# A change to a kernel

A Trainium2 kernel in raw Bass. Each change is traced through the code before it is run; then its result is given, and at the end why.

## The inputs

From the reference program:

~~~python
D_MODEL = 1024
BATCH = 1
SEQ = 256
DEPTH = 2
D_POOL = D_MODEL // 2
POOL_WINDOWS = (2, 4, 8, 16)
N_POOL_GROUPS = len(POOL_WINDOWS)
POOL_GROUP = D_POOL // N_POOL_GROUPS
D_ATTN = D_MODEL // 2
HEAD_DIM = 64
N_HEADS = D_ATTN // HEAD_DIM
DILATED_PATTERNS = ((128, 1), (512, 4), (2048, 16))
Q_BLOCK = 128
D_IN = D_POOL + 3 * D_ATTN
D_FF = 2816
N_EXPERTS = 8
TOP_K = 2
D_FF_EXPERT = 3584
EPS = 1e-6
N_DENSE = (DEPTH + 1) // 2
N_MOE = DEPTH // 2
D_MIX = D_MODEL
N_HEADS_A = 4
N_HEADS_B = 4
N_HEADS_C = D_MIX // HEAD_DIM - N_HEADS_A - N_HEADS_B
ROPE_DIM = HEAD_DIM // 4
ROPE_THETA = 500000.0
MOBA_BLOCK = 256
MOBA_TOPK = 3
DSA_TOPK = 256
IDX_HEADS = 8
IDX_DIM = 64
N_MOD = 9
RMS_EPS = 1e-6
NEG = -1e30
D_IN_2 = sum(SPLIT_SIZES)
_drawn_inputs = setup_inputs
def setup_inputs(seed=0):
    out = dict(first_inputs(seed))
    for name, value in second_inputs(seed + 1).items():
        if name != "x":
            out[name + "_2"] = value
    return out
def setup_inputs(seed=0):
    import zlib
    import numpy as np
    out = dict(_drawn_inputs(seed))
    spreads = {}
    factors = {'b_ada_2': 2.671, 'norm_g_2': 2.771, 'qk_g_2': 8.0, 'out_g_2': 4.263}
    for name, (base, spread) in spreads.items():
        noise = np.random.default_rng([zlib.crc32(name.encode()), seed]).standard_normal(out[name].shape)
        drawn = base * np.exp(spread * noise) if base else spread * noise
        out[name] = __import__('jax').numpy.asarray(drawn.astype(out[name].dtype))
    for name, factor in factors.items():
        out[name] = (out[name] * factor).astype(out[name].dtype)
    return out
~~~

## The kernel

This version passes the check below. Parts that the changes do not touch are left out, as marked.

~~~python
from contextlib import ExitStack
import concourse.bass as bass
import numpy as np
from concourse import mybir
P = 128
T = 256
D = 1024
KB = D // P
TT = T // P
D_FF = 2816
D_FFX = 3584
NE = 8
IDX = 8
NS = 4
TILE = 3072
FB = TILE // KB // P
COLS = FB * P
HD = 64
N_MOD = 9
EPS = 1e-6
NEG = -1e30
TAKEN = -3e38
TOPK = min(256, T // 4)
MODB = N_MOD * KB
CAP = 112
PAIRS = [(b, min(2, 13 - b)) for b in (8, 10, 12, 0, 2, 4, 6)]
IN1_F, IN1_V = 4, (256, 256)
IN2_F, IN2_V = 7, (384, 384, 264)
IN1 = IN1_F + len(IN1_V)
IN2 = IN2_F + len(IN2_V)
IN_TILES = ([("f", i) for i in range(IN1_F)] + [("v", i) for i in range(len(IN1_V))],
            [("f", 0), ("f", 1), ("v", 0), ("f", 2), ("f", 3), ("f", 4), ("v", 1), ("f", 5), ("f", 6), ("v", 2)])
IN_COLS = IN1_V, IN2_V
# ... lines 34 to 40 stand in the diff
ADA_PER = 2 * MODB // 4
ADA_SLOTS = 4
ADA_FFN = (0, 2, 3, 4)
MOD_BATCH = {5: 1, 6: 2, 7: 2, 8: 3, 9: 4, 10: 4}
STREAM = [IN1, OUTP, FF, IN1, OUTP, NE * FX] + [FF, IN2, OUTP, FF] * 2
STARTS = [sum(STREAM[:i]) for i in range(len(STREAM) + 1)]
N_TILES = STARTS[-1]
IN_STAGE = (0, 3, 7, 11)
FFN_STAGE = (2, 5, 6, 9, 10, 13)
MOE_STAGE = 5
HEADS = {0: 0, 1: 2, 2: 3, 5: 6, 6: 7, 7: 9, 8: 10, 9: 11, 10: 13}
HEAD_AT = {n: i for i, n in enumerate(HEADS)}
SECOND_AT = {n: i for i, n in enumerate(n for n in HEADS if HEADS[n] in FFN_STAGE)}
CAT_FIRST = 4
FINAL_AT = 8
WARM = 24
FINAL_BANK = 3
NORM_AFTER = {0: 2, 2: 6, 3: 8, 4: 9}
SPLITS = [STARTS[i] - (STREAM[MOE_STAGE] if i > MOE_STAGE else 0) for i in range(len(STREAM) + 1)]
SPLIT_INPUTS = ["n0", "c0", "n1", "n2", "c1", "n5", "n6", "c2", "n7", "n8", "n9", "c3", "n10"]
# ... lines 61 to 67 stand in the diff
    CONST[_n] = (_at, _w)
    _at += _w
N_CONST = _at
VEC = {}
_at = 0
for _n, _w in (("norm_mix", 2 * KB), ("norm_ffn", 2 * KB), ("final", KB), ("cat_g", 2 * KB),
               ("norm_g", 6 * KB), ("out_g", 2 * KB), ("qk_g", 8), ("b_ada", 2 * MODB), ("eps", 1)):
    VEC[_n] = (_at, _w)
    _at += _w
N_VEC = _at
EPS_AT = VEC["eps"][0]
def build(nc, x_in, wstream, astream, crow, wpool, wrouter, vectors, consts, out):
    fp32 = mybir.dt.float32
    fp32r = mybir.dt.float32r
    ALU = mybir.AluOpType
    ACT = mybir.ActivationFunctionType
    AX = mybir.AxisListType.X
    ctx = ExitStack()
    with ctx:
        def sb(name, shape, dtype=fp32):
            return ctx.enter_context(nc.sbuf_tensor(name, shape, dtype))
        def sem(name):
            return ctx.enter_context(nc.semaphore(name))
# ... lines 91 to 94 left out
        hT = sb("hT", [P, KB, T])
        cat = hT
# ... lines 97 to 99 left out
        proj = sb("proj", [P, 21, T])
# ... lines 101 to 105 left out
        spare = proj[:, 0:6, :].rearrange("p k t -> p (k t)")
        st_l = [proj[:, 8:13, :].rearrange("p k t -> p (k t)")[:, j * (T + P):(j + 1) * (T + P)] for j in range(3)]
# ... lines 108 to 112 left out
        o_sq = sq[:, 0:2, :], proj[:, 6:8, :]
# ... lines 114 to 123 left out
        ytok = proj[:, 0:2 * NE, :].rearrange("p (t j k) c -> p t j (k c)", t=TT, j=2)
        diag, gate = proj[:, 2 * NE, :], proj[:, 2 * NE + 1, :]
# ... lines 126 to 129 left out
        zeros = branch[:, 0:D]
        ada_w = proj[:, 0:ADA_SLOTS * D // T, :].rearrange("p k t -> p (k t)").rearrange(
# ... lines 132 to 152 left out
        wp = proj[:, 16:20, :].rearrange("p (g h) (i f) -> p (g h i) f", g=4, i=2)
        wr = sb("wr", [P, KB, NE])
        def C(name):
            a, w = CONST[name]
            return cst[:, a:a + w]
# ... lines 158 to 160 left out
        ps = ctx.enter_context(nc.psum_tensor("ps", [P, 8, 512], fp32))
# ... lines 162 to 204 left out
        in_copied = sem("in_copied")
# ... lines 206 to 257 left out
        xturn_ready = sem("xturn_ready")
        xhid_hi = sem("xhid_hi")
        xhid_lo = sem("xhid_lo")
        xdown_done = sem("xdown_done")
        ye_ready = sem("ye_ready")
        ys_ready = sem("ys_ready")
        ys_added = sem("ys_added")
        gu_wide = sem("gu_wide")
        sg_wide = sem("sg_wide")
        raw_wide = sem("raw_wide")
        hid_wide = sem("hid_wide")
        diag_wide = sem("diag_wide")
        gate_wide = sem("gate_wide")
        y_added = sem("y_added")
        gate_copied = sem("gate_copied")
        hid_raw = sem("hid_raw")
        hid_top = sem("hid_top")
        mod_step = sem("mod_step")
        mod_done = sem("mod_done")
# ... lines 277 to 283 stand in the diff
        cos_ready = sem("cos_ready")
        rope_ready = sem("rope_ready")
        il_ready = sem("il_ready")
        ir_ready = sem("ir_ready")
        ir_used = sem("ir_used")
        zt_ready = sem("zt_ready")
        l_ready = sem("l_ready")
        sp_ready = sem("sp_ready")
        spm_ready = sem("spm_ready")
        af_ready = sem("af_ready")
        arg_ready = sem("arg_ready")
        a_exp = sem("a_exp")
        barred_ready = sem("barred_ready")
        co_ready = sem("co_ready")
        co_copied = sem("co_copied")
        chain = {e: sem(f"chain_{e}") for e in ("dve", "act", "pool")}
        counts = {"dve": 0, "act": 0, "pool": 0}
        def after(engine, name, instruction):
            counts[name] += 1
# ... lines 303 to 321 left out
        UNITS_BEFORE = [0]
        for m in range(4):
            UNITS_BEFORE.append(UNITS_BEFORE[-1] + sum(in_units(m)))
# ... lines 325 to 329 left out
        for tiles in IN_TILES:
            units = []
            for i, (kind, j) in enumerate(tiles):
# ... lines 333 to 339 left out
        def bank_free(m, n):
            if n >= (4 if m < 2 else 19):
                return UNITS_BEFORE[m] + n - 1
            return max(UNITS_BEFORE[m] + n - 3, 1)
# ... lines 344 to 346 left out
        def turned_p(u, i, kt):
            if u % 2 == 0:
                return pT[:, i, u % 4 // 2, :]
            return proj[:, i if u % 4 == 1 else (4, 5, 8, 9)[i], kt * P:(kt + 1) * P]
        def unit_tile(m, u):
            i, _, _, last = UNITS[m // 2][u]
            return SPLITS[IN_STAGE[m]] + i, last
        not_last = {}
        n_ready = 0
        for m in range(4):
            for u in range(sum(in_units(m))):
                n_ready += not unit_tile(m, u)[1]
                not_last[m, u] = n_ready
        def wait_unit(engine, m, u):
            i, last = unit_tile(m, u)
            if last:
                engine.wait_ge(split_used, i + 1)
            else:
                engine.wait_ge(in_ready, not_last[m, u])
        def stick_bank(h):
            return (2, 4)[h] if h < 2 else (1, 0, 2)[(h - 2) % 3]
        def after_bank(h):
            return (5, 7)[h % 2]
        def weigh_bank(pair):
# ... lines 371 to 376 stand in the diff
            if HEADS[n] in FFN_STAGE:
                return slice(half * D, (half + 1) * D)
            cut = UP if n else TILE // 2
            return slice(half * cut, cut + half * (TILE - cut))
        def norm_at(n):
            return n - (n > 4)
        def head_half(n, k):
            if HEADS[n] not in FFN_STAGE and n:
                return {0: 0, UP // COLS: 1}.get(k)
            return {0: 0, KB // 2: 1}.get(k)
        Y_COUNT = {}
        done = 0
        for stage in Y_STAGE:
            if stage == MOE_STAGE:
                continue
            for k in range(KB):
                last = k == KB - 1 or (stage not in FFN_STAGE and k % FB == FB - 1)
                done += not last
                Y_COUNT[stage, k] = (last, SPLITS[stage + 1] if stage in FFN_STAGE
# ... lines 396 to 398 left out
        def _(sp):
# ... lines 400 to 417 left out
            for dst, src in ((cst[:, :], consts), (wp[:, :, :], wpool), (wr[:, :, :], wrouter)):
                sp.dma_start(dst, src).then_inc(consts_loaded, 16)
# ... lines 420 to 436 left out
        def _(pool):
# ... lines 438 to 459 left out
                        pool.wait_ge(ada_used, r * ADA_SLOTS + (at + i - ADA_SLOTS + 1))
                        pool.dma_start(ada_w[:, i, :], astream[bass.ds(r * ADA_SLOTS + (at + i), 1), :, :]
                                       .rearrange("a p n -> p (a n)")).then_inc(ada_in[i], 16)
            def windows(m):
                pool.wait_ge(in_copied, UNITS_BEFORE[m] + 8)
                if m == 0:
                    pool.wait_ge(consts_loaded, 16 * 3)
                src = upad
                for i, step in enumerate((1, 2, 4, 8)):
                    dst = win[i % 2]
                    after(pool, "pool", nc.gpsimd.tensor_tensor(
                        dst[:, i:4, 16:16 + T], src[:, i:4, 16:16 + T],
                        src[:, i:4, 16 - step:16 - step + T], ALU.add))
                    after(pool, "pool", nc.gpsimd.tensor_scalar(
                        sq[:, i, 16:T], dst[:, i, 32:16 + T], 0.5 / step, None, ALU.mult))
                    after(pool, "pool", nc.gpsimd.tensor_tensor(
                        sq[:, i, 0:16], dst[:, i, 16:32], C("invcnt")[:, i * 16:(i + 1) * 16], ALU.mult))
                    src = dst
# ... lines 478 to 489 stand in the diff
                    pool.wait_ge(sp_ready, n + h + 1)
                    nc.gpsimd.tensor_tensor(st_d[:, h % 4, 0, :], st_d[:, h % 4, 0, :],
                                            C("strict"), ALU.mult).then_inc(spm_ready, 1)
                    nc.gpsimd.tensor_tensor(st_d[:, h % 4, 1, :], st_d[:, h % 4, 1, :],
                                            C("barred"), ALU.add).then_inc(barred_ready, 1)
            def zero_slots():
                nc.gpsimd.memset(zeros, 0.0).then_inc(zero_set, 1)
                pool.wait_ge(zero_set, 1)
                for e in range(1, NE):
                    pool.dma_start(slot_rows[e * CAP:(e + 1) * CAP, :], zeros[0:CAP, :]).then_inc(zero_rows, 16)
                pool.dma_start(slot_out[(NE - 1) * CAP:NE * CAP, :], zeros[0:CAP, :]).then_inc(zero_rows, 16)
            def zero_outputs():
                pool.wait_ge(zero_rows, 16 * NE)
                pool.dma_start(slot_out[0:(NE - 1) * CAP, :], slot_rows[CAP:NE * CAP, :]).then_inc(zero_outs, 16)
            def token_rows():
                pool.wait_ge(slots_ready, 2)
                pool.wait_ge(ht_copied, 4)
                pool.wait_ge(zero_outs, 16)
# ... lines 508 to 554 left out
        def _(act):
# ... lines 556 to 568 left out
            def inverse_root(dst, log, squares, eps, scale=1.0):
                after(act, "act", nc.scalar.activation(log, squares, ACT.Ln, scale=scale, bias=eps))
                return nc.scalar.activation(dst, log, ACT.Exp, scale=-0.5)
            def norm(n):
# ... lines 573 to 595 left out
                if n == 3:
                    act.wait_ge(both_squares, 1)
                    after(act, "act", nc.scalar.activation(both[:, KB:2 * KB], both[:, 0:KB], ACT.Ln))
# ... lines 599 to 604 left out
                if n < 3:
                    split_input(f"n{n}", hT, h_ready, KB * n)
                elif n >= 5:
                    for k in range(KB):
# ... lines 609 to 615 left out
                        if n == 5:
                            nc.scalar.activation(hT[:, k, :], xT[:, k, :], ACT.Square).then_inc(final_sq, 1)
# ... lines 618 to 629 left out
            def split_input(name, src, ready, before):
                for k in range(KB):
                    act.wait_ge(ready, before + k + 1)
                    nc.scalar.activation(a_hi[:, k, :], src[:, k, :], ACT.Copy).then_inc(ah_ready, 1)
# ... lines 634 to 652 left out
            def in_copies(m, first=0, end=None):
                stage = IN_STAGE[m]
                for n, (i, kind, at, last) in list(enumerate(UNITS[m // 2]))[first:end]:
                    bank = unit_bank(m, n)
                    wait_unit(act, m, n)
                    if kind == "v":
                        cols, (v, tt) = IN_COLS[m // 2], at
                        a, b = sum(cols[:v]), sum(cols[:v + 1])
                        nc.scalar.activation(vtok[:, tt, a:b], ps[:, bank, 0:b - a], ACT.Copy)\
                            .then_inc(in_copied, 1)
                    else:
                        if m < 2 and 4 <= at < 8:
                            dst, scale = upad[:, at - 4, 16:16 + T], 1.0
                        else:
                            isq = at in (0, 1, 8, 9) if m < 2 else (13 <= F_ORDER[at] < 17)
                            dst = proj[:, QKV_DST[at] if m < 2 else F_ORDER[at], :]
                            scale = HD ** -0.5 if isq else 1.0
                        nc.scalar.activation(dst, ps[:, bank, 0:T], ACT.Copy, scale=scale).then_inc(in_copied, 1)
                    if last:
                        if i + 2 < STREAM[stage]:
# ... lines 673 to 678 stand in the diff
                for g in range(2):
                    dst = hT[:, 4 * g:4 * g + 4, :]
                    act.wait_ge(qss_ready, 2 * (m - 2) + g + 1)
                    inverse_root(dst, dst, ps[:, 4 + 2 * g:6 + 2 * g, :].rearrange("p b (h t) -> p (b h) t", h=2),
                                 V("eps")).then_inc(root_ready, 1)
            def relus(m, jobs):
                for i in jobs:
                    nk, at = P * (i // 8 + 1), 16 * (m - 2) + i
                    act.wait_ge(il_ready, at + 1)
                    if at >= 8:
                        act.wait_ge(ir_used, at - 7)
                    nc.scalar.activation(relu_l[:, i % 8, 0:nk], ps[:, index_bank(i), 0:nk], ACT.Relu)\
                        .then_inc(ir_ready, 1)
            def exps(u):
                nk, at = P * (u % 2 + 1), 16 * (u % 2)
                act.wait_ge(max_ready, u + 1)
                for h in range(4):
                    nc.scalar.activation(sm2[u % 2][:, h, 0:nk], sm2[u % 2][:, h, 0:nk], ACT.Exp,
# ... lines 697 to 707 left out
            def copy_turned(u):
                act.wait_ge(pt_ready, u + 1)
                if u >= 8:
                    tt = u % 2
                    act.wait_ge(o_ready, u)
                    dst = pT[:, :, 0:tt + 1, :]
                    src = ps[:, 6:8, :].rearrange("p b (h k t) -> p (b h) k t", h=2, k=TT)[:, :, 0:tt + 1, :]
                elif u % 2 == 0:
                    dst = pT[:, :, u % 4 // 2, :]
                    src = ps[:, 2:4, :].rearrange("p b (h k t) -> p (b h) k t", h=2, k=TT)[:, :, 0, :]
                else:
                    dst = proj[:, 0:4, :].rearrange("p (a b) t -> p a b t", a=2) if u % 4 == 1 else \
                        proj[:, 4:12, :].rearrange("p (a b) t -> p a b t", a=2)[:, :, 0:2, :]
                    src = ps[:, 2:4, :].rearrange("p a (b t) -> p a b t", b=2)
                nc.scalar.activation(dst, src, ACT.Copy).then_inc(pt_copied, 1)
            def pair_squares(m, b):
                act.wait_ge(o_copied, 4 * m + b - 2)
                nc.scalar.activation(proj[:, 12:14, :] if b == 4 else sq[:, 0:2, :], cat[:, b:b + 2, :],
# ... lines 726 to 734 left out
            def first_root(m):
                act.wait_ge(css_ready, 2 * m + 1)
                inverse_root(proj[:, 14, :], proj[:, 14, :], SS[:, 0:T], V("eps"), 1.0 / 512).then_inc(cat_root, 1)
            def second_root(m):
                act.wait_ge(css_ready, 2 * m + 2)
                inverse_root(proj[:, 15, :], proj[:, 15, :], ps[:, 7, 0:T], V("eps"), 1.0 / 512).then_inc(cat_root, 1)
            def o_root(m, j):
                dst = o_root_of(j)
                act.wait_ge(o_sums, 6 * (m - 2) + j + 1)
                inverse_root(dst, dst, ps[:, 6, 0:dst.shape[1] * T].rearrange("p (b t) -> p b t", t=T), V("eps"))\
# ... lines 745 to 787 left out
            def log_term(m, h):
# ... lines 789 to 793 left out
                term = st_l[n % 4]
                after(act, "act", nc.scalar.activation(term, z, ACT.Abs))
                after(act, "act", nc.scalar.activation(term, term, ACT.Exp, scale=-1.0))
                nc.scalar.activation(term, term, ACT.Ln, bias=1.0).then_inc(l_ready, 1)
# ... lines 798 to 1030 left out
        def _(dve):
# ... lines 1032 to 1039 left out
            def norm(n):
# ... lines 1041 to 1059 left out
                def scaled(k):
                    if n < 4:
                        g = V("norm_ffn" if n % 2 else "norm_mix", (n // 2) * KB + k)
                        nc.vector.scalar_tensor_tensor(hT[:, k, :], xT[:, k, :], g, norm_s[:, 1, :],
# ... lines 1064 to 1068 left out
                def rest(k):
# ... lines 1070 to 1076 left out
                    else:
                        dve.wait_ge(h_ready, KB * n + k + 1)
                        nc.vector.tensor_tensor(a_lo[:, k, :], hT[:, k, :], a_hi[:, k, :],
# ... lines 1080 to 1139 left out
            def divided(u):
                nk, buf, at = P * (u % 2 + 1), sm2[u % 2], 16 * (u % 2)
                dve.wait_ge(exp_ready, 4 * (u + 1))
                after(dve, "dve", nc.vector.reciprocal(small[:, at + 8:at + 12], small[:, at + 4:at + 8]))
# ... lines 1144 to 1146 left out
            def cat_scaled(m, p):
                k = p
                if m < 2:
                    g, by = V("cat_g", m * KB + k), proj[:, 14 + k // 4, :]
# ... lines 1151 to 1176 left out
            def mixer1(m):
                u, stage = 4 * m, IN_STAGE[m]
                first = CAT_FIRST
                masks = [C(f"lmult{i}") for i in range(2)]
# ... lines 1181 to 1193 left out
                for p in range(first):
                    cat_scaled(m, p)
                lo_outproj(m, 0, 1)
                divided(u + 3)
                for p in range(first):
                    cat_rest(m, p)
                for h in range(2):
                    lo_outproj(m, 1, h)
                cat_norm(m)
            def mixer2(m):
                l = m - 2
                tiles = STREAM[IN_STAGE[m]]
                def qk_scaled(blocks):
                    for b in blocks:
                        dve.wait_ge(root_ready, 2 * l + b // 4 + 1)
                        nc.vector.scalar_tensor_tensor(proj[:, b, :], proj[:, b, :],
                                                       qkg[:, 4 * l + b // 2:4 * l + b // 2 + 1],
                                                       hT[:, b, :], ALU.mult, ALU.mult).then_inc(qk_ready, 1)
# ... lines 1212 to 1223 stand in the diff
                        .then_inc(rope_ready, 1)
                def indexed(i):
                    n, tt = 16 * l + i, i // 8
                    nk = P * (tt + 1)
                    dve.wait_ge(ir_ready, n + 1)
                    if i % 8 == 0:
                        so_far = C(f"cmask{tt}")
                    else:
                        so_far = select[tt][:, 0:nk]
                        dve.wait_ge(ir_used, n)
                    nc.vector.scalar_tensor_tensor(select[tt][:, 0:nk], relu_l[:, i % 8, 0:nk],
                                                   vtok[:, tt, i % 8:i % 8 + 1], so_far,
                                                   ALU.mult, ALU.add).then_inc(ir_used, 1)
                def take_eight(i):
                    dve.wait_ge(ir_used, 16 * l + 8 * (i // 8) + 8)
                    sc = select[i // 8][:, 0:P * (i // 8 + 1)]
                    after(dve, "dve", nc.vector.max(top8[:, :], sc))
                    after(dve, "dve", nc.vector.match_replace(sc, top8[:, :], sc, TAKEN))
                def allowed(tt):
                    sc = select[tt][:, 0:P * (tt + 1)]
                    after(dve, "dve", nc.vector.tensor_scalar(sc, sc, 2 * NEG * 1e7, -NEG,
                                                              ALU.is_le, ALU.mult))
                    after(dve, "dve", nc.vector.scalar_tensor_tensor(sc, sc, NEG, C(f"cmask{tt}"),
                                                                     ALU.add, ALU.add))
                def softplus(h):
# ... lines 1249 to 1253 left out
                    after(dve, "dve", nc.vector.scalar_tensor_tensor(
# ... lines 1255 to 1270 left out
                dve.wait_ge(in_copied, UNITS_BEFORE[m] + 8)
# ... lines 1272 to 1299 left out
                masked(u, C("cmask0"))
                roped(6)
                divided(u)
                masked(u + 1, C("cmask1"))
# ... lines 1304 to 1397 left out
            def both_norms():
                g = V("final", 0, KB)
                after(dve, "dve", nc.vector.tensor_tensor(both[:, 0:KB], g, g, ALU.mult))
                nc.vector.tensor_scalar(both[:, 0:KB], both[:, 0:KB], EPS, 1.0 / D, ALU.add, ALU.mult)\
                    .then_inc(both_squares, 1)
                after(dve, "dve", nc.vector.tensor_tensor(both[:, 2 * KB:3 * KB], gs[:, 0, :], g, ALU.mult))
                after(dve, "dve", nc.vector.tensor_scalar(both[:, 3 * KB:3 * KB + 1], V("eps"), EPS, None, ALU.mult))
# ... lines 1405 to 1423 left out
            def moe_wide():
# ... lines 1425 to 1428 left out
                with nc.vector.Fori(0, NE) as e:
                    nc.vector.tensor_tensor(
                        diag.rearrange("p (t c) -> p t c", t=TT),
                        C("ident").unsqueeze(1).broadcast_to([P, TT, P]),
# ... lines 1433 to 1463 left out
            def moe_fast():
# ... lines 1465 to 1468 left out
                def spot(e, tt):
                    nc.vector.tensor_scalar(gplace[:, tt, 0:CAP], C("slots"), rt[:, 1, tt, e:e + 1],
# ... lines 1471 to 1539 left out
            def router():
# ... lines 1541 to 1548 left out
                iota = C("iota").unsqueeze(1).broadcast_to([P, TT, NE])
                def bc(a):
                    return a.broadcast_to([P, TT, NE])
                def first_max(mx, onehot):
                    after(dve, "dve", nc.vector.tensor_reduce(mx, lg, AX, ALU.max))
                    tt_(t0, lg, bc(mx), ALU.is_lt)
                    after(dve, "dve", nc.vector.tensor_scalar(t0, t0, 1000.0, None, ALU.mult))
                    tt_(t0, t0, iota, ALU.add)
                    after(dve, "dve", nc.vector.tensor_reduce(idx, t0, AX, ALU.min))
                    tt_(onehot, iota, bc(idx), ALU.is_equal)
                after(dve, "dve", nc.vector.tensor_copy(
                    lg, ps[:, 6, T:T + TT * NE].rearrange("p (t e) -> p t e", t=TT)))
                first_max(m1, oh1)
                after(dve, "dve", nc.vector.tensor_scalar(t1, oh1, TAKEN, None, ALU.mult))
# ... lines 1563 to 1569 left out
                after(dve, "dve", nc.vector.tensor_copy(
                    t0, ps[:, 7, 0:TT * NE].rearrange("p (t e) -> p t e", t=TT)))
                for tt in range(TT):
                    nc.vector.tensor_scalar(place[:, tt, 0:CAP], C("slots"), rt[:, 1, tt, 0:1],
                                            rt[:, 0, tt, 0:1], ALU.is_equal, ALU.mult)\
                        .then_inc(place_ready, 1)
                after(dve, "dve", nc.vector.tensor_reduce(m1[:, 0, :], ps[:, 7, TT * NE:(TT + 1) * NE], AX, ALU.max))
# ... lines 1577 to 1580 left out
            def tt_(o, a, b, op):
                after(dve, "dve", nc.vector.tensor_tensor(o, a, b, op))
            def slots():
                t0, t1, oh1, oh2, own = (rt[:, i, :, :] for i in (1, 2, 3, 4, 6))
                iota = C("iota").unsqueeze(1).broadcast_to([P, TT, NE])
                after(dve, "dve", nc.vector.tensor_scalar(t1, t0, CAP - 1.0, None, ALU.min))
                after(dve, "dve", nc.vector.scalar_tensor_tensor(t1, iota, float(CAP), t1, ALU.mult, ALU.add))
                for j, onehot in enumerate((oh1, oh2)):
                    tt_(own, onehot, t1, ALU.mult)
                    after(dve, "dve", nc.vector.tensor_reduce(rt[:, 5, :, 1 + j:2 + j], own, AX, ALU.add))
                    nc.vector.tensor_scalar(slot_of[:, j, :].unsqueeze(2), rt[:, 5, :, 1 + j:2 + j], 0.0, None, ALU.add)\
                        .then_inc(slots_ready, 1)
            def gates():
# ... lines 1594 to 1599 left out
                after(dve, "dve", nc.vector.tensor_scalar(idx, e2, 1.0, None, ALU.add))
                after(dve, "dve", nc.vector.reciprocal(g1, idx))
# ... lines 1602 to 1605 left out
            def modulation(g):
                cols = slice(g * ADA_PER, (g + 1) * ADA_PER)
                dve.wait_ge(ada_used, (g + 1) * ADA_PER)
                after(dve, "dve", nc.vector.tensor_tensor(mod_all[:, cols], mod_all[:, cols],
# ... lines 1610 to 1617 left out
                if g == 0:
                    for i in range(0, 8):
                        nc.vector.tensor_scalar(qkg[:, i:i + 1], V("qk_g", i),
                                                HD ** -0.5 if i % 2 == 0 else 1.0, None, ALU.mult)\
# ... lines 1622 to 1650 left out
        def _(pe):
            mm = nc.tensor.matmul
            pe.wait_ge(const_set, 4)
            for _ in range(WARM):
                mm(ps[:, 7, 0:P], ones[:, :], ones[:, :], start=True, stop=True)
            pe.wait_ge(x_loaded, 16 * 2)
            def mm3(o, stationary, moving, start, stop):
                mm(o, stationary[0], moving[0], start=start, stop=False, skip_group_check=True)
                mm(o, stationary[0], moving[1], start=False, stop=False, skip_group_check=True)
                return mm(o, stationary[1], moving[0], start=False, stop=stop, skip_group_check=True)
# ... lines 1661 to 1668 left out
            def norm(n):
                for i, k in enumerate((0, 2, 6, 4, 7)):
# ... lines 1671 to 1674 left out
                    ins = mm(SS[:, 0:T], ones[:, :], sq[:, k, :], start=i == 0, stop=i == 4)
                ins.then_inc(ss_ready, 1)
                if n in HEADS:
                    for _ in range(6):
                        mm(ps[:, 7, 0:T], ones[:, :], xT[:, 0, :] if n == 0 else C("cos"), start=True, stop=True)
            def final_sum():
                for k in range(KB):
                    pe.wait_ge(final_sq, k + 1)
                    ins = mm(ps[:, FINAL_BANK, 0:T], ones[:, :], hT[:, k, :], start=k == 0, stop=k == KB - 1)
# ... lines 1684 to 1691 left out
            def inproj(m, n):
                u = UNITS_BEFORE[m]
                stage = IN_STAGE[m]
                if u:
                    pe.wait_ge(in_copied, u)
# ... lines 1697 to 1704 left out
                for n, (i, kind, at, last) in enumerate(UNITS[m // 2]):
                    if i:
                        bank = unit_bank(m, n)
                        pe.wait_ge(in_copied, bank_free(m, n))
# ... lines 1709 to 1727 left out
            def between_units1(m, n):
                u = 4 * m
                if n == 4:
                    pe.wait_ge(consts_loaded, 16 * 3)
                    pe.wait_ge(in_copied, UNITS_BEFORE[m] + 4)
# ... lines 1733 to 1740 left out
                if n == 12:
                    pe.wait_ge(d_ready, m + 1)
                    for g in range(4):
                        ins = mm(ps[:, 6 + g // 2, (g % 2) * T:(g % 2 + 1) * T], wp[:, 4 * m + g, :],
                                 sq[:, g, :], start=True, stop=True)
                        if g % 2:
                            ins.then_inc(z_ready, 1)
                    pe.wait_ge(in_copied, UNITS_BEFORE[m] + 12)
                    scores(u + 2, 0, 6, 10)
                if n == 13:
                    scores(u + 3, 1, 6, 10)
                    sums(m, 0)
                    sums(m, 1)
                if n == 14:
                    pe.wait_ge(pt_copied, u + 2)
                    turned(u + 2, 0)
            def between_units(m, n):
                l, u, before = m - 2, 4 * m, UNITS_BEFORE[m]
                if n == 15:
                    pe.wait_ge(qsq_ready, l + 1)
                    pe.wait_ge(ir_ready, 16 * (l + 1))
                    for b in range(KB):
                        ins = mm(ps[:, 4 + b // 2, (b % 2) * T:(b % 2 + 1) * T], C("headmean"), hT[:, b, :],
# ... lines 1764 to 1782 stand in the diff
                    r = (j % 2) * HD
                    if i == 0:
                        pe.wait_ge(rope_ready, len(PAIRS) * l + 3)
                    if i >= 4:
                        pe.wait_ge(ir_ready, at - 3)
                    mm(ps[:, index_bank(i), 0:P * (tt + 1)], proj[r:r + HD, 8 + j // 2, tt * P:(tt + 1) * P],
                       proj[r:r + HD, 12, 0:P * (tt + 1)], start=True, stop=True).then_inc(il_ready, 1)
                if n == 20:
                    pe.wait_ge(qk_ready, 8 * (l + 1))
                    pe.wait_ge(rope_ready, len(PAIRS) * l + 5)
                    scores(u, 0, 0, 2)
                if n == 21:
                    scores(u + 1, 1, 0, 2)
                if n == 22:
                    pe.wait_ge(rope_ready, len(PAIRS) * (l + 1))
                    turned(u, 0)
                    scores(u + 2, 0, 4, 6)
                if n == 23:
                    pe.wait_ge(in_copied, before + 19)
# ... lines 1802 to 1814 left out
            def outproj1(m):
# ... lines 1816 to 1826 left out
                if m < 2:
                    pe.wait_ge(in_copied, UNITS_BEFORE[m] + 15)
                    values(u, 0, 0)
                    pe.wait_ge(in_copied, UNITS_BEFORE[m] + 16)
# ... lines 1831 to 1867 left out
            def fill(bank, n):
                for _ in range(n):
                    mm(ps[:, bank, 0:T], ones[:, :], C("cos"), start=True, stop=True)
            def scores(u, tt, qb, kb):
# ... lines 1872 to 1874 left out
                for h in range(4):
                    r = (h % 2) * HD
                    ins = mm(ps[:, bank + h % 2, (h // 2) * T:(h // 2) * T + nk],
                             proj[r:r + HD, qb + h // 2, tt * P:(tt + 1) * P],
                             proj[r:r + HD, kb + h // 2, 0:nk], start=True, stop=True)
                ins.then_inc(s_ready, 1)
            def turned(u, tt):
                pe.wait_ge(p_ready, u + 1)
                for i in range(4):
                    for kt in range(tt + 1):
                        at = (i % 2) * T + kt * P
                        ins = nc.tensor.transpose(ps[:, (2 if u < 8 else 6) + i // 2, at:at + P],
                                                  sm2[u % 2][:, i, kt * P:(kt + 1) * P], C("ident"))
                ins.then_inc(pt_ready, 1)
            def values(u, tt, v0):
# ... lines 1890 to 1895 left out
                for h in range(4):
                    r = (h % 2) * HD
                    for kt in range(tt + 1):
                        i = 2 * (h % 2) + h // 2
                        ins = mm(ps[r:r + HD, bank, (h // 2) * P:(h // 2 + 1) * P],
                                 vtok[:, kt, v0 + h * HD:v0 + (h + 1) * HD],
# ... lines 1902 to 1904 left out
            def sums(m, part):
# ... lines 1906 to 1908 left out
                else:
                    ins = column_sums(ps[:, 7, 0:T], proj[:, 12:14, :] if part == 2 else sq[:, 0:2, :],
# ... lines 1911 to 1913 left out
            def column_sums(o, squares, start=True, stop=True):
                for b in range(2):
                    ins = mm(o, ones[:, :], squares[:, b, :], start=start and b == 0, stop=stop and b == 1)
                return ins
            def o_sum(m, j):
# ... lines 1919 to 1928 left out
                for b in range(squares.shape[1]):
                    ins = mm(ps[:, 6, b * T:(b + 1) * T], C("headmean"), squares[:, b, :], start=True, stop=True)
# ... lines 1931 to 1934 left out
            def logits(m, h):
                l = m - 2
                r, b = (h % 2) * HD, h // 2
                if h < 4:
                    pe.wait_ge(in_copied, UNITS_BEFORE[m] + (25, 25, 26, 27)[h])
# ... lines 1940 to 1944 left out
                mm(z[:, 0:T], proj[r:r + HD, 17 + b, 0:P], proj[r:r + HD, 13 + b, :],
                   start=True, stop=True)
                mm(z[:, T:T + P], proj[r:r + HD, 17 + b, P:T], proj[r:r + HD, 13 + b, P:T],
                   start=True, stop=True).then_inc(zt_ready, 1)
            def tails(m, h):
# ... lines 1950 to 1959 left out
                mm(a[:, 0:T], C("after"), spm[:, 0:T], start=True, stop=False)
                mm(a[:, P:T], ones[:, :], spm[:, T:T + P], start=False, stop=True)
                mm(a[:, T:T + P], C("after"), spm[:, T:T + P], start=True, stop=True).then_inc(af_ready, 1)
            def weigh(m, h):
                l = m - 2
                nn = 8 * l + h
                r, b = (h % 2) * HD, h // 2
# ... lines 1967 to 1973 left out
                o = ps[r:r + HD, weigh_bank(b), :]
                v0 = IDX + 512 + h * HD
                mm(o[:, 0:T], vtok[:, 0, v0:v0 + HD], st_a[nn % 4][:, 0:T], start=True, stop=False)
                mm(o[:, P:T], vtok[:, 1, v0:v0 + HD], st_a[nn % 4][:, T:T + P], start=False,
# ... lines 1978 to 2008 left out
            def ffn(f, n, norm_n):
                base, stage = chunks_before(f), FFN_STAGE[f]
                q0 = SPLITS[stage]
                def up(c, r=0):
# ... lines 2013 to 2016 left out
                    for k, g in [(k, g) for k in range(KB) for g in range(2)] if c < 2 else \
# ... lines 2018 to 2027 left out
                        mm(ps[:, bank, :], hi, a_parts[:, :, k, :], start=k == 0, stop=k == KB - 1,
                           skip_group_check=True)
                        ins = mm(ps[:, bank, 0:T], lo, a_hi[:, k, :], start=False, stop=k == KB - 1,
# ... lines 2031 to 2058 left out
            def router():
                for k in range(KB):
                    wait_h(3, k)
                    ins = mm(ps[0:NE, 6, 0:T], wr[:, k, :], hT[:, k, :], start=k == 0, stop=k == KB - 1)
                ins.then_inc(logit_rows, 1)
                for i in range(4):
                    if i == 2:
                        pe.wait_ge(logit_copied, 1)
                        for tt in range(TT):
                            ins = nc.tensor.transpose(ps[:, 6, T + tt * NE:T + (tt + 1) * NE],
                                                      logit_row[:, tt * P:(tt + 1) * P], C("ident")[0:NE, 0:NE])
# ... lines 2070 to 2072 left out
                    for j in range(4):
                        ins = nc.tensor.transpose(ps[:, 4 + i % 2, j * P:(j + 1) * P],
                                                  hT[:, 4 * (i % 2) + j, (i // 2) * P:(i // 2 + 1) * P],
                                                  C("ident"))
# ... lines 2077 to 2080 left out
                before = C("strict")[:, 0:P]
                mm(ps[:, 7, 0:NE], before, m0, start=True, stop=True)
                mm(ps[:, 7, NE:2 * NE], before, m1, start=True, stop=False)
                mm(ps[:, 7, NE:2 * NE], ones[:, :], m0, start=False, stop=True)
                mm(ps[:, 7, 2 * NE:3 * NE], ones[:, :], m0, start=True, stop=False)
                mm(ps[:, 7, 2 * NE:3 * NE], ones[:, :], m1, start=False, stop=True).then_inc(pos_ready, 1)
                fill(0, 2)
                pe.wait_ge(ht_copied, 4)
            def moe_wide():
                t0 = STARTS[MOE_STAGE]
                def up(j, c, n_in):
# ... lines 2092 to 2095 left out
                    for g in range(2):
                        for k in range(KB):
                            ins = mm(ps[:, 4 + b, g * T:(g + 1) * T], w[:, k, g, :], hT[:, k, :],
                                     start=k == 0, stop=k == KB - 1)
                    ins.then_inc(gu_wide, 1)
                def down(j, c, n_in, first=False):
# ... lines 2102 to 2105 left out
                    for d in range(KB):
                        ins = mm(Y[:, d, :], w[:, d, :], hid[:, b, :], start=first and d % 2 == 0,
                                 stop=False, skip_group_check=True)
                    ins.then_inc(tile_used, 1)
                with nc.tensor.Fori(0, NE) as e:
                    pe.wait_ge(diag_wide, e + 1)
                    for tt in range(TT):
                        ins = mm(ps[:, 6, tt * P:(tt + 1) * P], ones[:, :], diag[:, tt * P:(tt + 1) * P],
# ... lines 2114 to 2129 left out
            def gather(half, bank):
                for k in range(4 * half, 4 * half + 4):
                    for tt in range(TT):
                        ins = mm(ps[:, bank, (k % 4) * CAP:(k % 4 + 1) * CAP], htok[:, tt, k * P:(k + 1) * P],
                                 place[:, tt, 0:CAP], start=tt == 0, stop=tt == TT - 1)
                ins.then_inc(xg_ready, 1)
            def moe_fast():
                def turn(n, r):
                    pe.wait_ge(xmul_ready, r * FX + (n + 3))
                    pe.wait_ge(xhid_lo, r * FX + (n + 2))
                    nc.tensor.transpose(ps[:, 6, 0:CAP], hid[0:CAP, n % 2, 0:P], C("ident")[0:CAP, 0:CAP]).then_inc(xturn_ready, 1)
                def up(n, r, first=False):
                    b, n_e = n % 2, n // FX
                    pe.wait_ge(xmul_ready, r * FX + (n + 1))
                    for k in range(KB):
# ... lines 2145 to 2153 left out
                        if k == 4 and not first:
                            turn(n - 1, r)
# ... lines 2156 to 2159 left out
                def down(n, r):
# ... lines 2161 to 2163 left out
                    for i, (h, w) in enumerate(((hid_hi, wd_hi), (hid_hi, wd_lo), (hid_lo, wd_hi))):
                        for half in range(2):
                            ins = mm(ps[0:CAP, bank + half, :], h[:, b, 0:CAP], w[:, b, half * D // 2:(half + 1) * D // 2],
                                     start=c == 0 and i == 0, stop=c == FX - 1 and i == 2, skip_group_check=True)
                    ins.then_inc(xdown_done, 1)
                def turn_rows(n_e, half):
                    for k in range(4 * half, 4 * half + 4):
                        ins = nc.tensor.transpose(ps[:, 7, (k % 4) * CAP:(k % 4 + 1) * CAP],
                                                  rows[0:CAP, k * P:(k + 1) * P], C("ident")[0:CAP, 0:CAP])
                    ins.then_inc(xg_ready, 1)
                def turn_back(half, bank):
                    for d in range(4 * half, 4 * half + 4):
                        for tt in range(TT):
                            at = (d % 2) * T + tt * P
                            ins = nc.tensor.transpose(ps[:, bank + d % 4 // 2, at:at + P],
                                                      ytok[:, tt, 0, d * P:(d + 1) * P], C("ident"))
                    ins.then_inc(ys_ready, 1)
                def scatter_half(half, bank):
                    for d in range(4 * half, 4 * half + 4):
                        ins = mm(ps[:, bank + d % 4 // 2, (d % 2) * T:(d % 2 + 1) * T], ye[0:CAP, d * P:(d + 1) * P],
                                 scatter[0:CAP, :], start=d % 2 == 0, stop=True, skip_group_check=True)
                    ins.then_inc(ys_ready, 1)
                def expert(n_e, r, last=False):
                    for c in range(FX):
                        n = n_e * FX + c
                        if last and c == FX - 1:
                            turn(n, r)
# ... lines 2191 to 2210 left out
                        if n_e == 0 and c == TURN:
                            pe.wait_ge(gplace_ready, TT)
                            pe.wait_ge(xg_lo, 2)
                            for tt in range(TT):
                                ins = nc.tensor.transpose(ps[0:CAP, 7, tt * P:(tt + 1) * P],
                                                          gplace[:, tt, 0:CAP], C("ident"))
# ... lines 2217 to 2257 left out
    w = np.pad(w, ((0, 0), (0, n * COLS - f)))
    return w.reshape(KB, P, n, COLS).transpose(2, 1, 0, 3).reshape(n, P, TILE)
def _value_tiles(w):
    n = w.shape[1] // 256
    t = w.reshape(KB, P, n, 256).transpose(2, 1, 0, 3).reshape(n, P, 2 * D)
    return np.concatenate([t, np.zeros((n, P, TILE - 2 * D), np.float32)], axis=2)
def _ffn_tiles(wg, wu, wd):
    n = wg.shape[1] // P
    gu = np.stack([w.reshape(KB, P, n, P).transpose(2, 1, 0, 3) for w in (wg, wu)], axis=3)
    return np.concatenate([gu.reshape(n, P, 2 * D), wd.reshape(n, P, D)], axis=2)
def _col(v):
    return np.asarray(v).reshape(-1, P).T
def _constants():
    c = np.zeros((P, N_CONST), np.float32)
    def put(name, a):
        at, w = CONST[name]
        c[:, at:at + w] = a.reshape(P, w)
    i = np.arange(P)
# ... lines 2276 to 2287 stand in the diff
        k = np.arange(P * (tt + 1))[None, :]
        d = q - k
        put(f"cmask{tt}", np.where(d >= 0, 0.0, NEG))
        many = sum(((d >= 0) & (d <= w) & (d % s == 0)).astype(np.float32)
                   for w, s in ((128, 1), (512, 4), (2048, 16)))
        put(f"lmult{tt}", np.where(many > 0, np.log(np.maximum(many, 1.0)), NEG))
    strict = np.concatenate([(i[:, None] < t[None, :]), (P + i[:, None] < t[None, P:])], axis=1)
    put("strict", strict.astype(np.float32))
    put("barred", np.where(strict, 0.0, -NEG))
    inv = np.float32(500000.0) ** (-np.arange(0, 16, 2, dtype=np.float32) / np.float32(16))
    ang = t.astype(np.float32)[:, None] * inv.astype(np.float32)[None, :]
# ... lines 2299 to 2305 stand in the diff
                                  (P, 4 * 16)))
    put("iota", np.broadcast_to(np.arange(NE), (P, NE)))
    put("slots", np.broadcast_to(np.arange(CAP), (P, CAP)))
    return c
def kernel(**inputs):
    import concourse.bacc as bacc
    from concourse.bass_utils import run_bass_kernel_spmd
    a = {k: np.asarray(v) for k, v in inputs.items()}
    stream = np.empty((N_TILES, P, TILE), np.float32)
    at = 0
    def add(tiles):
        nonlocal at
        stream[at:at + len(tiles)] = tiles
        at += len(tiles)
    for l in range(2):
        u, q, k, v = np.split(a["w_in"][l], 4, axis=1)
        add(_proj_tiles(np.concatenate([q[:, :256], k[:, :256], u, q[:, 256:], k[:, 256:]], axis=1)))
        add(_value_tiles(v))
        add(_proj_tiles(a["w_out"][l]))
# ... lines 2325 to 2368 left out
~~~

## The check

Each version is built for the chip and then run in the instruction-level simulator with its race detector on. The run must end, and the outputs must be finite and agree with the reference within bounds. A version can fail by a data race, a semaphore race, a deadlock, NaN or inf, wrong values, a read of memory that it has not written, or a refusal by the build. The simulator fills memory that was never written with NaN and refuses most reads of bytes that still belong to an earlier tile.

## Change 1, to the kernel above

~~~diff
--- before.py
+++ after.py
@@ -34,7 +34,6 @@
 QKV_DST = (4, 5, 8, 9, None, None, None, None, 6, 7, 10, 11)
 F_ORDER = (8, 9, 10, 11, 12, 0, 1, 2, 3, 4, 5, 6, 7, 13, 17, 14, 18, 15, 19, 16, 20)
 INDEX_JOBS = {8: range(4), 9: range(4, 8), 10: range(8, 12), 11: range(12, 16)}
-ROPE_JOBS = {4: (0,), 5: (1,), 6: (2,), 17: (3,), 18: (4,), 19: (5,), 20: (6,)}
 OUTP = -(-KB // FB)
 FF = D_FF // P
 FX = D_FFX // P
@@ -61,7 +60,7 @@
 Y_STAGE = (1, 2, 4, 5, 6, 8, 9, 10, 12, 13)
 CONST = {}
 _at = 0
-for _n, _w in (("ident", P), ("headmean", P), ("rot", P), ("after", P),
+for _n, _w in (("ident", P), ("headmean", P), ("after", P),
                ("cmask0", P), ("cmask1", T),
                ("lmult0", P), ("lmult1", T), ("strict", T + P), ("barred", T + P), ("cos", T), ("sin", T),
                ("invcnt", 4 * 16), ("iota", NE), ("slots", CAP)):
@@ -277,7 +276,7 @@
         qsq_ready = sem("qsq_ready")
         qss_ready = sem("qss_ready")
         qk_ready = sem("qk_ready")
-        rot_ready = sem("rot_ready")
+        swapped = [sem(f"swapped{i}") for i in range(len(PAIRS))]
         root_ready = sem("root_ready")
         o_sums = sem("o_sums")
         o_rooted = sem("o_rooted")
@@ -371,6 +370,8 @@
             return (4, 3)[pair % 2]
         def o_root_of(j):
             return o_sq[j] if j < 2 else sq[:, j + 2:j + 3, :]
+        def swap_tile(b):
+            return hT[:, b % 8:b % 8 + 2, :]
         def index_bank(i):
             return 4 + i % 4
         def head_part(n, half):
@@ -478,12 +479,34 @@
                 nc.gpsimd.tensor_tensor(sq[:, 0:4, :], sq[:, 0:4, :], upad[:, :, 16:16 + T],
                                         ALU.subtract).then_inc(d_ready, 1)
             def ropes(m):
-                n = len(PAIRS) * (m - 2)
-                for i, (b, w) in enumerate(PAIRS):
-                    pool.wait_ge(rot_ready, n + i + 1)
+                l = m - 2
+                n = len(PAIRS) * l
+                def swap(i):
+                    b, w = PAIRS[i]
+                    if b < KB:
+                        pool.wait_ge(qk_ready, 8 * l + b + w)
+                    else:
+                        pool.wait_ge(in_copied, UNITS_BEFORE[m] + b - 8 + w)
+                    for h in range(0, P, HD):
+                        for half in range(2):
+                            dst, src = h + 8 * half, h + 8 * (1 - half)
+                            pool.dma_start(swap_tile(b)[dst:dst + 8, 0:w, :], proj[src:src + 8, b:b + w, :])\
+                                .then_inc(swapped[i], 16)
+                def turn(i):
+                    b, w = PAIRS[i]
+                    pool.wait_ge(swapped[i], 64 * (l + 1))
                     nc.gpsimd.tensor_tensor(proj[:, b:b + w, :], proj[:, b:b + w, :],
                                             C("cos").unsqueeze(1).broadcast_to([P, w, T]), ALU.mult)\
                         .then_inc(cos_ready, 1)
+                for i in range(3):
+                    swap(i)
+                for i in range(3):
+                    turn(i)
+                swap(3)
+                for i in range(4, len(PAIRS)):
+                    swap(i)
+                    turn(i - 1)
+                turn(len(PAIRS) - 1)
             def sticks(m):
                 n = 8 * (m - 2)
                 for h in range(8):
@@ -673,6 +696,7 @@
                             hi_tile(stage, i + 2)
             def key_squares(m):
                 act.wait_ge(in_copied, UNITS_BEFORE[m] + 15)
+                act.wait_ge(rope_ready, len(PAIRS) * (m - 2) + 3)
                 nc.scalar.activation(hT[:, :, :], proj[:, 0:8, :], ACT.Square)\
                     .then_inc(qsq_ready, 1)
             def key_root(m):
@@ -1212,12 +1236,12 @@
                 def roped(i):
                     b, w = PAIRS[i]
                     n = len(PAIRS) * l + i
-                    dve.wait_ge(rot_ready, n + 1)
+                    dve.wait_ge(swapped[i], 64 * (l + 1))
                     if n >= 2:
                         dve.wait_ge(rope_ready, n - 1)
                     term = rope_t[:, i % 2, 0:w, :]
                     after(dve, "dve", nc.vector.tensor_tensor(
-                        term, ps[:, 7 - i % 2, 0:w * T].rearrange("p (b t) -> p b t", t=T),
+                        term, swap_tile(b)[:, 0:w, :],
                         C("sin").unsqueeze(1).broadcast_to([P, w, T]), ALU.mult))
                     dve.wait_ge(cos_ready, n + 1)
                     nc.vector.tensor_tensor(proj[:, b:b + w, :], proj[:, b:b + w, :], term, ALU.add)\
@@ -1764,19 +1788,6 @@
                                  start=True, stop=True)
                         if b % 4 == 3:
                             ins.then_inc(qss_ready, 1)
-                for j in ROPE_JOBS.get(n, ()):
-                    if j == 3:
-                        pe.wait_ge(root_ready, 2 * (l + 1))
-                    b, w = PAIRS[j]
-                    i = len(PAIRS) * l + j
-                    if b < KB:
-                        pe.wait_ge(qk_ready, 8 * l + b + w)
-                    else:
-                        pe.wait_ge(in_copied, before + b - 8 + w)
-                    if i >= 2:
-                        pe.wait_ge(rope_ready, i - 1)
-                    mm(ps[:, 7 - j % 2, 0:w * T], C("rot"), proj[:, b:b + w, :], start=True, stop=True)\
-                        .then_inc(rot_ready, 1)
                 for i in INDEX_JOBS.get(n, ()):
                     at = 16 * l + i
                     tt, j = divmod(i, 8)
@@ -2276,12 +2287,6 @@
     t = np.arange(T)
     put("ident", np.eye(P))
     put("headmean", np.where(i[:, None] // HD == i[None, :] // HD, 1.0 / HD, 0.0))
-    rot = np.zeros((P, P))
-    for h in range(0, P, HD):
-        for a in range(8):
-            rot[h + a + 8, h + a] = -1.0
-            rot[h + a, h + a + 8] = 1.0
-    put("rot", rot)
     put("after", (i[:, None] > i[None, :]).astype(np.float32))
     for tt in range(TT):
         q = tt * P + i[:, None]
@@ -2299,7 +2304,7 @@
     cos, sin = np.ones((P, T), np.float32), np.zeros((P, T), np.float32)
     for h in range(0, P, HD):
         for a in range(16):
-            cos[h + a], sin[h + a] = np.cos(ang[:, a % 8]), np.sin(ang[:, a % 8])
+            cos[h + a], sin[h + a] = np.cos(ang[:, a % 8]), (1 if a >= 8 else -1) * np.sin(ang[:, a % 8])
     put("cos", cos)
     put("sin", sin)
     put("invcnt", np.broadcast_to(np.concatenate([1.0 / np.minimum(t[:16] + 1, w) for w in (2, 4, 8, 16)]),
~~~

### Trace

1. The hunks in order.
- `ROPE_JOBS` goes.
- `"rot"` leaves `CONST`, so `cst` shrinks by 128 columns.
- `rot_ready` goes and seven `swapped[i]` arrive.
- `swap_tile(b)` is a view of `hT[:, b % 8:b % 8 + 2, :]`.
- Pool `ropes` gains four DMAs per pair from `proj` to `hT`, and a new order of swaps and turns.
- ACT `key_squares` gains a wait on `rope_ready`.
- DVE `roped` waits on `swapped[i]` and reads `hT` instead of PSUM bank 7 or 6.
- PE loses the rope matmuls and their waits.
- The `rot` table goes.
- The `sin` table gains a sign.

2. Arithmetic. The old product gave out[h+a] = -x[h+a+8] and out[h+a+8] = x[h+a] for a < 8, with zero elsewhere. The new DMA at h=64, half=1 has `dst` 72 and `src` 64; half=0 has `dst` 64 and `src` 72. With `(1 if a >= 8 else -1)`, row 64 gets -sin times x[72] and row 72 gets +sin times x[64]. Both signs match the old table, and cos is unchanged.

3. What do the other 48 rows of each head give? No DMA writes partitions 16 to 63 and 80 to 127 of the tile, so `hT` supplies them. `sin` starts as `np.zeros` and stays zero there, so the product is 0 for any finite value. `hT` is allocated over all 128 partitions and has been filled by earlier norms and, as `cat`, by mixer outputs. For pairs 3 to 6 it holds `inverse_root` results, finite because `eps` is in the logarithm. No NaN source appears.

4. Shapes. `PAIRS` is (8,2), (10,2), (12,1), (0,2), (2,2), (4,2), (6,2). The tiles are hT[0:2], [2:4], block 4 alone, [0:2], [2:4], [4:6], [6:8]. Each DMA is 8 partitions by w by 256, fp32 on both sides, partition in dim 0 only. The Trainium skill's DMA page says a cast needs GpSimd and that dim 0 alone gives the partition; there is no cast here, and every view starts with a partition slice. The DVE's two SBUF inputs, `hT` and `cst`, both start at partition 0.

5. Counts. Four DMAs at 16 each give 64 per pair and layer. For l=0 the wait is 64; for l=1 it is 128. Can part of one DMA stand in for another? The DMA page warns of shared semaphores at intermediate values, but 64 is the whole sum, and Pool waits for it in `turn(i)` before the next layer's DMAs are issued. No later increment can meet an earlier wait.

6. Reads of `proj` by the DMAs. Pair 0 waits for `in_copied` at base+2, pair 1 at +4, pair 2 at +5. `F_ORDER` begins 8, 9, 10, 11, 12, and the first two tiles are both "f" with `FB` = 3, so those counts cover blocks 8 to 12. Pairs 3 to 6 wait for `qk_ready` 8l+2, +4, +6, +8, which `qk_scaled` raises block by block. `turn` overwrites `proj` in place with cos only after `swapped[i]`, and DVE adds `term` after `cos_ready` n+1. Turns run 0, 1, 2, then 3, 4, 5 within the loop, then 6, so the `cos_ready` numbering holds.

7. The first three swaps write hT[0:5]. Is anyone still reading that as the norm output? DVE reads `hT` in `nc.vector.tensor_tensor(a_lo[:, k, :], hT[:, k, :], a_hi[:, k, :]` only in the `else` branch, for the first norms; the norms ahead of these swaps (n >= 5) go through `sq`, and the projection contracts over all k of the split parts. A copied first unit implies those parts were complete, though PE's waits on them are among the left-out lines. ACT's own earlier norm work precedes its copies. Other printed readers of `hT`, such as PE's `final_sum` and `router`, come before this mixer.

8. Then `key_squares` writes all of `hT`. DVE must have finished reading swap tile 2 by then. The added `act.wait_ge(rope_ready, len(PAIRS) * (m - 2) + 3)` covers three ropes: 3 for l=0 and 10 for l=1. Each rope increment follows the `term` multiply that read the tile, and DVE waited for the DMA first. That closes both hazards. It makes no cycle of its own: index jobs at n=8 already wait for the same count, and the PE step at n=15 waits for all sixteen relus.

9. Swaps 3 to 6 overwrite the roots. `qk_scaled` reads `hT[:, b, :]` and then increments; swap 3 waits for +2, so blocks 0 and 1 are spent. Swap 6 waits for all eight. The PE headmean reads of `hT` precede `qss_ready`, which precedes the in-place roots, `root_ready` and `qk_ready`. The chain is complete.

10. Later `cat` writes alias the same tiles. `turned(u, 0)` at n=22 waits for `rope_ready` at 7(l+1), so attention values come after every rope read. Stick logits wait for copied unit 25 and later, behind n=22 on the PE queue. Outputs into `cat` therefore follow the last `hT` read.

11. The removed PE block carried a wait for both roots at n=17. Can banks 4 to 7 be overwritten while ACT reads the sums? At n=20 PE waits for `qk_ready` 8(l+1), which includes both root groups. Projection units 18 to 20 use `unit_bank`, which is not printed; units 16 and 17 already ran with no such wait. Banks 6 and 7 no longer carry rotations, which only removes accesses.

12. Can the Pool order lock? `turn(3)` comes behind `swap(4)`, needing `qk_ready` +4; `turn(4)` behind `swap(5)`, needing +6; `turn(5)` behind `swap(6)`, needing +8. DVE must scale blocks 2 and 3 before `roped(3)`, 4 and 5 before `roped(4)`, 6 and 7 before `roped(5)`. The calls are in left-out lines; only `roped(6)` after `masked(u)` is printed, and it needs only `turn(6)`. PE at n=20 wants all eight scalings and five ropes, which fits scaling first but does not prove it. This stays the open risk.

13. Six more semaphores net and less SBUF raise no visible limit. The riskiest access is the swap DMA into `hT`, closed before the squares by the `rope_ready` wait and before reuse by `qk_ready`. The forecast is a pass, with a lock through the unseen DVE call order as the main alternative.

Verdict before the run: it passes the check (chance of passing: 75 in 100).

### Result

The version passed the check.

## Why change 1 passed

A near version failed with a semaphore race:

~~~text
SemaphoreRace: DVE (I-11932) waits for semaphore $225 swapped >= 64, which can be met by Pool (I-1813) (incremented it to 16), Pool (I-1814) (incremented it to 32), Pool (I-1815) (incremented it to 48), Pool (I-1816) (incremented it to 64) and also by Pool (I-1818) (incremented it to 80), Pool (I-1819) (incremented it to 96), Pool (I-1820) (incremented it to 112), Pool (I-1821) (incremented it to 128): on hardware the wait may pass after either.
~~~

From that version to this one:

~~~diff
--- before.py
+++ after.py
@@ -277,5 +277,5 @@
         qss_ready = sem("qss_ready")
         qk_ready = sem("qk_ready")
-        swapped = sem("swapped")
+        swapped = [sem(f"swapped{i}") for i in range(len(PAIRS))]
         root_ready = sem("root_ready")
         o_sums = sem("o_sums")
@@ -492,8 +492,8 @@
                             dst, src = h + 8 * half, h + 8 * (1 - half)
                             pool.dma_start(swap_tile(b)[dst:dst + 8, 0:w, :], proj[src:src + 8, b:b + w, :])\
-                                .then_inc(swapped, 16)
+                                .then_inc(swapped[i], 16)
                 def turn(i):
                     b, w = PAIRS[i]
-                    pool.wait_ge(swapped, 64 * (n + i + 1))
+                    pool.wait_ge(swapped[i], 64 * (l + 1))
                     nc.gpsimd.tensor_tensor(proj[:, b:b + w, :], proj[:, b:b + w, :],
                                             C("cos").unsqueeze(1).broadcast_to([P, w, T]), ALU.mult)\
@@ -1237,5 +1237,5 @@
                     b, w = PAIRS[i]
                     n = len(PAIRS) * l + i
-                    dve.wait_ge(swapped, 64 * (n + 1))
+                    dve.wait_ge(swapped[i], 64 * (l + 1))
                     if n >= 2:
                         dve.wait_ge(rope_ready, n - 1)
~~~

The riskiest place is the swap: `for i in range(3): swap(i)` issues twelve DMAs before any `turn`, so three pairs can be in flight at once.

The near version counted them all on one `swapped`. Its DVE wait was `64 * (n + 1)`; the message's `>= 64` fits n = 0, so likely pair 0 of the first layer. The message gives two ways to reach 64: the four increments I-1813 to I-1816, or increments from I-1818 to I-1821, likely the next pair's DMAs. The wait could then pass with part of pair 0 missing.

The rule is in the message and in the Trainium skill's DMA page: DMAs in flight that share a semaphore can fill each other's count, since completion is not in issue order.

Here `.then_inc(swapped[i], 16)` gives each pair its own count. Four DMAs make exactly 64 per layer, so `64 * (l + 1)` means all four. The next layer's increments cannot come early: Pool's `turn(i)` takes the full count, and PE's `pe.wait_ge(rope_ready, len(PAIRS) * (l + 1))` holds the first layer until all seven ropes are done.

Reuse of `hT` is held by `key_squares`' wait on `rope_ready` and by the `qk_ready` waits. A chip run: not run.

The trace in hindsight. Step 5 decided it: four DMAs of 16 make 64, 128 by the second layer, and the wait takes the whole sum of one pair. It names Pool's wait but not DVE's; Pool's wait covers that one too, since it puts the next layer's increments after the ones that DVE counts.

Steps 7, 11 and 12 rested on left-out lines: PE's waits on the split parts, `unit_bank`, and the order of the `roped` and `qk_scaled` calls. The pass settles step 12's lock, and shows no hazard in the simulator for steps 7 and 11; it does not print those lines, nor settle the chip.

To carry over. When a change issues several groups of DMAs before the first wait, check whether a consumer's threshold can be reached by another group's increments; a semaphore per group, waited at that group's full sum, keeps the count unambiguous.
